# A change to a kernel

A Trainium2 kernel in raw Bass. Each change is traced through the code before it is run; then its result is given, and at the end why.

## The inputs

From the reference program:

~~~python
D_MODEL = 1024
BATCH = 1
SEQ = 256
DEPTH = 2
N_MIXERS = 2
SB_HEADS = 16
SB_HEAD_DIM = D_MODEL // SB_HEADS
Q_BLOCK = 128
RET_HEADS = 8
RET_QK_DIM = D_MODEL // RET_HEADS
RET_V_DIM = 2 * RET_QK_DIM
RET_CHUNK = 128
ROPE_BASE = 10000.0
N_EXPERTS = 16
N_GROUPS = 4
EXPERTS_PER_GROUP = N_EXPERTS // N_GROUPS
TOP_K = 2
D_EXPERT = D_MODEL // 2
N_SB = (DEPTH + 1) // 2
N_RET = DEPTH // 2
DEEPNORM_ALPHA = (2 * DEPTH) ** 0.25
DEEPNORM_BETA = (8 * DEPTH) ** -0.25
LN_EPS = 1e-5
DEPTH_2 = 1
SSM_WIDTH = D_MODEL // 2
SSM_GROUP = 16
SSM_GROUPS = SSM_WIDTH // SSM_GROUP
SSM_STATE = 64
DT_MIN = 1e-3
DT_MAX = 1e-1
ATTN_HEADS = 8
ATTN_KV_HEADS = 2
HEAD_DIM = 64
ATTN_WIDTH = ATTN_HEADS * HEAD_DIM
IDX_HEADS = 8
IDX_DIM = 32
TOPK_MAX = 256
ROPE_THETA = 10000.0
NEG_BIG = -1e30
PEER_HEADS = 8
PEER_KEYS = 128
PEER_EXPERTS = PEER_KEYS * PEER_KEYS
PEER_KEY_DIM = 128
PEER_TOPK = 16
PEER_CHUNK = 128
NORM_EPS = 1e-6
IN_WIDTH = sum(IN_SPLITS)
_drawn_inputs = setup_inputs
def setup_inputs(seed=0):
    out = dict(first_inputs(seed))
    for name, value in second_inputs(seed + 1).items():
        if name != "x":
            out[name + "_2"] = value
    return out
def setup_inputs(seed=0):
    import zlib
    import numpy as np
    out = dict(_drawn_inputs(seed))
    spreads = {}
    factors = {'ret_gn_g': 2.8,
     'a_re_2': 200.0,
     'norm_f_g_2': 22.945,
     'a_im_2': 30.376,
     'log_dt_2': 30.824,
     'b_re_2': 37.92,
     'b_im_2': 37.152,
     'c_re_2': 35.232,
     'c_im_2': 38.168}
    for name, (base, spread) in spreads.items():
        noise = np.random.default_rng([zlib.crc32(name.encode()), seed]).standard_normal(out[name].shape)
        drawn = base * np.exp(spread * noise) if base else spread * noise
        out[name] = __import__('jax').numpy.asarray(drawn.astype(out[name].dtype))
    for name, factor in factors.items():
        out[name] = (out[name] * factor).astype(out[name].dtype)
    return out
~~~

## The kernel

This version passes the check below. Parts that the changes do not touch are left out, as marked.

~~~python
from contextlib import ExitStack
import concourse.bass as bass
import numpy as np
from concourse import mybir
from concourse.alu_op_type import AluOpType as ALU
F32 = mybir.dt.float32
BF16 = mybir.dt.bfloat16
I32 = mybir.dt.int32
F32R = mybir.dt.float32r
U32 = mybir.dt.uint32
ACT = mybir.ActivationFunctionType
AX = mybir.AxisListType
P = 128
T = 256
TT = T // P
D = 1024
KD = D // P
# ... lines 18 to 59 left out
        self.bank = ctx.enter_context(nc.psum_tensor("bank", [P, 8, 512], F32))
# ... lines 61 to 103 left out
    K.fetched = max(K.fetched, upto)
def wait_chunk(pe, K, n):
    pe.wait_ge(K.landed[n % RING], 16 * (n // RING + 1))
def feature_product(pe, K, n, xT, bank0, slot=None, land=None):
    if n is not None:
        slot, land = n % RING, 16 * (n // RING + 1)
    pe.wait_ge(K.landed[slot], land)
    w = K.ring[:, slot, :].rearrange("p (k c) -> p k c", k=KD)
    for c in range(4):
        out = K.bank[:, bank0 + c // 2, (c % 2) * T:(c % 2 + 1) * T]
        for k in range(KD):
            last = pe.matmul(out, w[:, k, c * P:(c + 1) * P], xT[:, k, :], start=(k == 0), stop=(k == KD - 1))
    last.then_inc(K.chunk_used, 1)
def token_product(pe, K, n, xT, banks, cols=COLS, kt=KD, start=True, stop=True):
    wait_chunk(pe, K, n)
    w = K.ring[:, n % RING, 0:kt * cols].rearrange("p (k c) -> p k c", k=kt)
    for tt in range(TT):
        for k in range(kt):
            last = pe.matmul(banks[tt], xT[:, k, tt * P:(tt + 1) * P], w[:, k, :],
                             start=(start and k == 0), stop=(stop and k == kt - 1))
    last.then_inc(K.chunk_used, 1)
class SplitProducts:
    Q = 4
    def __init__(self, K, scope, name, n0, x=None, x_done=False):
        split = lambda n, shape: scope.enter_context(K.nc.sbuf_tensor(f"{name}_{n}", [P] + shape, F32R))
        self.K, self.n0 = K, n0
        self.w_hi, self.w_lo = split("w_hi", [self.Q, KD * P]), split("w_lo", [self.Q, KD * P])
        self.x_done = x_done
        self.x_hi, self.x_lo = x or (split("x_hi", [KD, T]), split("x_lo", [KD, T]))
        self.hi_made, self.lo_made, self.used, self.x_high, self.x_low = (
            K.sem(f"{name}_{s}") for s in ("w_high", "w_low", "w_used", "x_high", "x_low"))
    def quarter(self, n, q, by_columns):
        w = self.K.ring[:, n % RING, :]
        if by_columns:
            return w.rearrange("p (k c) -> p k c", k=KD)[:, :, q * P:(q + 1) * P]
        return w.rearrange("p (q k c) -> p q k c", q=self.Q, k=2)[:, q, :, :]
    def shaped(self, w, q, by_columns):
        return w[:, q, :].rearrange("p (k c) -> p k c", k=KD if by_columns else 2)
    def high_x(self, act):
        act.activation(self.x_hi[:], self.K.hT[:], ACT.Copy).then_inc(self.x_high, 1)
    def low_x(self, dve):
        dve.wait_ge(self.x_high, 1)
        dve.tensor_tensor(self.x_lo[:], self.K.hT[:], self.x_hi[:].bitcast(F32), ALU.subtract).then_inc(self.x_low, 1)
    def high_quarter(self, act, n, q, by_columns):
        if q == 0:
            act.wait_ge(self.K.landed[n % RING], 16 * (n // RING + 1))
        done = self.Q * (n - self.n0) + q
        if done >= self.Q:
            act.wait_ge(self.used, done - self.Q + 1)
        act.activation(self.shaped(self.w_hi, q, by_columns), self.quarter(n, q, by_columns),
                       ACT.Copy).then_inc(self.hi_made, 1)
    def high(self, act, n, by_columns):
        for q in range(self.Q):
            self.high_quarter(act, n, q, by_columns)
    def low(self, pool, n, by_columns):
        for q in range(self.Q):
# ... lines 160 to 175 stand in the diff
        pe.sem_inc(self.K.chunk_used, 1)
    def token_quarter(self, pe, n, q, banks, x=None, part=0, start=True, stop=True):
        x_hi, x_lo = x or (self.x_hi, self.x_lo)
        pe.wait_ge(self.lo_made, self.Q * (n - self.n0) + q + 1)
        high, low = (self.shaped(w, q, False) for w in (self.w_hi, self.w_lo))
        for tt in range(TT):
            for k2 in range(2):
                k, mine = 2 * q + k2, slice(tt * P, (tt + 1) * P)
                pe.matmul(banks[tt], x_hi[:, part + k, mine], high[:, k2, :], start=(start and k == 0), stop=False)
                pe.matmul(banks[tt], x_hi[:, part + k, mine], low[:, k2, :], start=False, stop=False)
                last = pe.matmul(banks[tt], x_lo[:, part + k, mine], high[:, k2, :], start=False, stop=(stop and k == KD - 1))
        last.then_inc(self.used, 1)
    def feature_step(self, pe, n, k, banks):
        if k == 0:
            pe.wait_ge(self.lo_made, self.Q * (n - self.n0 + 1))
        for q in range(self.Q):
            out = self.K.bank[:, banks[q], 0:T]
            high, low = (self.shaped(w, q, True)[:, k, :] for w in (self.w_hi, self.w_lo))
            pe.matmul(out, high, self.x_hi[:, k, :], start=(k == 0), stop=False)
            pe.matmul(out, high, self.x_lo[:, k, :], start=False, stop=False)
            last = pe.matmul(out, low, self.x_hi[:, k, :], start=False, stop=(k == KD - 1))
            if k == KD - 1:
                last.then_inc(self.used, 1)
    def retire(self, pe, n):
        pe.wait_ge(self.used, self.Q * (n - self.n0 + 1))
        pe.sem_inc(self.K.chunk_used, 1)
    def token_product(self, pe, n, banks):
        for q in range(self.Q):
            self.token_quarter(pe, n, q, banks)
        self.retire(pe, n)
def first_buffers(K, scope):
    sb = lambda n, shape, dt=F32: scope.enter_context(K.nc.sbuf_tensor(n, shape, dt))
    K.hT = sb("hT", [P, KD, T])
    K.mod = sb("mod", [P, 3 * D])
    K.ring = sb("ring", [P, RING, CHUNK])
    K.c_row = sb("c_row", [P, D])
    K.mods, K.mod_bias = sb("mods", [P, 4, MODS]), sb("mod_bias", [P, 4, MODS])
    K.ln_cols, K.cols = sb("ln_cols", [P, 2, 4, KD]), sb("cols", [P, 2, KD])
    K.router, K.router_b = sb("router", [P, KD, EXPERTS]), sb("router_b", [P, EXPERTS])
def split_buffers(K, scope):
    K.halves = scope.enter_context(K.nc.sbuf_tensor("halves", [P, 2, KD * T], F32R))
    K.x_hi, K.x_lo = (K.halves[:, i, :].rearrange("p (k t) -> p k t", k=KD) for i in range(2))
class Modulations:
    def __init__(self, K, scope, name, blocks, slots):
        self.K, self.blocks, self.slots = K, blocks, slots
        self.ring = scope.enter_context(K.nc.sbuf_tensor(f"{name}_mod_ring", [P, slots, D], F32))
        self.junk = K.mod[:, D:2 * D].bitcast(BF16).rearrange("p (b k) -> p b k", b=2)
        self.landed = [K.sem(f"{name}_mod_in{i}") for i in range(slots)]
        self.used = K.sem(f"{name}_mod_used")
    def fetch(self, sp, first, last):
        for b in range(first, last):
            if b >= self.slots:
                sp.wait_ge(self.used, b - self.slots + 1)
# ... lines 229 to 245 left out
class GateRow:
    def __init__(self, K, name, row, banks):
        self.K, self.row, self.banks = K, row, banks
        self.column, self.diagonal, self.made, self.taken = (
            K.sem(f"{name}_gate_{s}") for s in ("column", "diagonal", "made", "taken"))
# ... lines 251 to 259 left out
    def tensor(self, pe):
        pe.wait_ge(self.diagonal, KD)
        for i in range(2):
            pe.matmul(self.K.bank[:, self.banks + i, :], self.K.ones_neg, self.diag[:, 4 * i:4 * i + 4, :], start=True,
                      stop=True).then_inc(self.made, 1)
    def scalar_take(self, act):
        for i in range(2):
            act.wait_ge(self.made, i + 1)
            act.activation(self.K.mod[:, 2 * D + i * 512:2 * D + (i + 1) * 512], self.K.bank[:, self.banks + i, :], ACT.Copy,
                           scale=-1.0).then_inc(self.taken, 1)
def occupy(pe, K, bank, times):
    for _ in range(times):
        pe.matmul(K.bank[:, bank, :], K.ident, K.consts[:, 0:4, :], start=True, stop=True)
def turn_tokens(pe, K, h, h_ready, turned):
    for tt in range(TT):
# ... lines 275 to 290 left out
class LayerNorm:
    def __init__(self, K, scope, name, s, split=False, last=False, by_half=False):
        self.K, self.s, self.split, self.last, self.by_half = K, s, split, last, by_half
# ... lines 294 to 299 left out
    def tensor_turn(self, pe, tt, occupied=0):
        occupy(pe, self.K, 6, occupied)
# ... lines 302 to 310 left out
    def scalar_take(self, act, tt):
        K, mine = self.K, slice(tt * P, (tt + 1) * P)
# ... lines 313 to 317 left out
        if self.split:
            act.wait_ge(self.y_made, 2 * TT)
            for half, ready in ((0, self.h_first), (1, self.h_second)):
                act.wait_ge(ready, tt + 1)
                ks = slice(4 * half, 4 * half + 4)
                act.activation(K.x_hi[:, ks, mine], K.hT[:, ks, mine], ACT.Copy).then_inc(self.x_high, 1)
# ... lines 324 to 327 left out
        K, c, s, cols = self.K, self.c, self.s, slice(half * 512, (half + 1) * 512)
# ... lines 329 to 336 left out
        K, c, s = self.K, self.c, self.s
# ... lines 338 to 343 left out
    def vector_take(self, dve, tt):
        K, c, mine = self.K, self.c, slice(tt * P, (tt + 1) * P)
# ... lines 346 to 350 left out
        if self.split:
            for half in range(2):
                dve.wait_ge(self.x_high, 2 * tt + half + 1)
                ks = slice(4 * half, 4 * half + 4)
                c.step(dve.tensor_tensor(K.x_lo[:, ks, mine], K.hT[:, ks, mine], K.x_hi[:, ks, mine].bitcast(F32), ALU.subtract))
# ... lines 356 to 358 left out
def stick_breaking_stage(K):
    nc = K.nc
    n0 = START["sb_in"]
    W = T + P
    act_done, dve_done, q_zeroed, zeroed = (K.sem(f"sb_{s}") for s in ("act_done", "dve_done", "q_zeroed", "v_zeroed"))
    with ExitStack() as stage:
# ... lines 365 to 376 left out
        with ExitStack() as scope, nc.Block() as block:
            products = SplitProducts(K, scope, "sb_in", n0, (K.x_hi, K.x_lo), True)
# ... lines 379 to 393 left out
            def _(pool):
                pool.memset(qz[:], 0.0).then_inc(q_zeroed, 1)
                pool.memset(vz[:], 0.0).then_inc(zeroed, 1)
                products.low(pool, n0, True)
                for k in range(KD):
                    pool.wait_ge(x_high, k + 1)
                    pool.tensor_tensor(K.x_lo[:, k, :], K.hT[:, k, :], K.x_hi[:, k, :].bitcast(F32), ALU.subtract).then_inc(x_low, 1)
                for j in range(1, 6):
                    products.low(pool, n0 + j, j < 4)
            @block.tensor
            def _(pe):
# ... lines 405 to 410 left out
                for k in range(KD):
                    pe.wait_ge(x_low, k + 1)
                    products.feature_step(pe, n0, k, FIRST_BANKS)
                products.retire(pe, n0)
                for j in range(1, 6):
# ... lines 416 to 421 left out
                    if j < 4:
                        products.feature_product(pe, n0 + j, b)
                    else:
                        products.token_product(pe, n0 + j, [K.bank[:, b + tt, :] for tt in range(TT)])
            def empty(eng, i, done):
# ... lines 427 to 431 left out
                for j in range(6):
                    if i == 0 and j < 5:
                        products.high(eng, n0 + j + 1, j + 1 < 4)
# ... lines 435 to 458 left out
            def _(act):
# ... lines 460 to 471 left out
                products.high(act, n0, True)
                act.wait_ge(bias_ready, 1)
                for k in range(KD):
# ... lines 475 to 483 left out
                    act.activation(K.x_hi[:, k, :], K.hT[:, k, :], ACT.Copy).then_inc(x_high, 1)
# ... lines 485 to 593 left out
        with ExitStack() as scope, nc.Block() as block:
# ... lines 595 to 603 left out
            def _(pe):
# ... lines 605 to 623 left out
                occupy(pe, K, 1, 1)
# ... lines 625 to 654 left out
def moe_stage(K, layer):
    nc = K.nc
    name = f"moe{layer}"
    n0, n_end = START[name], next_start(name)
# ... lines 659 to 663 left out
    with ExitStack() as stage:
# ... lines 665 to 689 left out
        Q = 4
# ... lines 691 to 769 left out
        made, spread_w, slot_taken, hot_ready, wide_ready, gathered, slots_h, slots_l, y_low = (
            s_(s) for s in ("made", "spread_w", "slot_taken", "hot_ready", "wide", "gathered", "slots_h", "slots_l", "y_low"))
# ... lines 772 to 780 left out
        def tensor_gathered(pe):
# ... lines 782 to 793 left out
            def spread_hot():
# ... lines 795 to 799 left out
                last.then_inc(made, 1)
# ... lines 801 to 811 left out
            def up_product(i, r, m):
                def product(q, high, low):
                    for k in (2 * q, 2 * q + 1):
# ... lines 815 to 821 left out
                        pe.matmul(K.bank[:, m, :], x_high, high[:, cols], start=(k == 0), stop=False)
                        pe.matmul(K.bank[:, m, :], x_high, low[:, cols], start=False, stop=False)
                        last = pe.matmul(K.bank[:, m, :], x_low, high[:, cols], start=False, stop=(k == KD - 1))
# ... lines 825 to 831 left out
            def down_product(c, e, r):
                def product(q, high, low):
                    x_high, x_low = hid_hi[:, q * P:(q + 1) * P], hid_lo[:, q * P:(q + 1) * P]
                    for x, w, first, final in ((x_high, high, True, False), (x_high, low, False, False), (x_low, high, False, True)):
                        for dh in range(2):
                            last = pe.matmul(K.bank[:, 6 + dh, :], x, w[:, dh * 512:(dh + 1) * 512],
                                             start=(first and r == 0 and q == 0),
                                             stop=(final and r == PER_GROUP - 1 and q == Q - 1))
                    return last
                pe.wait_ge(hid_l, e)
                quarters(c, product)
            def experts(i):
                for r in range(PER_GROUP):
                    e = number(i, r)
                    if r == 0 and i is not None:
                        down_product(chunk(i, -1, 2), PER_GROUP * i + (PER_GROUP - 1), 2)
                    if i is not None or r:
                        pe.wait_ge(silu_done, e)
                    up_product(i, r, 0)
                    if i is None and r == 0:
                        spread_hot()
                    if i is None and r == 1:
                        pe.wait_ge(copied, 1)
                        pe.wait_ge(slot_taken, 1)
                    if i is not None or r:
                        turn_hidden(e)
                    up_product(i, r, 1)
                    if i is None and r == 2:
                        gate.tensor(pe)
                    if r < PER_GROUP - 1 and (i is not None or r):
                        if r == 1 and i is not None:
                            pe.wait_ge(y_low, i + 1)
                        down_product(chunk(i, r, 2), e, (r - 1) % PER_GROUP)
            experts(None)
            for i in range(GROUPS - 1):
                experts(i)
            down_product((LAST_DOWN - 1, 0), EXPERTS - 1, PER_GROUP - 2)
            turn_hidden(EXPERTS)
            down_product((LAST_DOWN, 0), EXPERTS, PER_GROUP - 1)
            pe.wait_ge(gate.taken, 2)
            def scatter(tt, dh, groups):
                for g in groups:
                    for n, half in enumerate((y_hi, y_lo)):
                        last = pe.matmul(K.bank[:, 2 * tt + dh, :], hotT[:, g, tt * P:(tt + 1) * P],
                                         half[:, g, dh * 512:(dh + 1) * 512], start=(g == 0 and n == 0),
                                         stop=(g == GROUPS - 1 and n == 1))
                if g == GROUPS - 1:
                    last.then_inc(norm.y_made, 1)
            for dh in range(2):
                scatter(0, dh, range(GROUPS - 1))
            pe.wait_ge(y_low, GROUPS)
            for dh in range(2):
                scatter(0, dh, (GROUPS - 1,))
            for dh in range(2):
                scatter(1, dh, range(GROUPS))
# ... lines 887 to 892 stand in the diff
                for q in range(Q):
                    if q == 0:
                        act.wait_ge(K.landed[at % RING], 16 * (at // RING + 1) if isinstance(c[1], int) else
                                    16 * (3 * PER_GROUP // RING) * c[2] + 16 * (at // RING + 1))
                    act.wait_ge(q_used, Q * c[1] + (Q * c[0] + q + 1))
                    act.activation(w_hi[:, q, :], K.ring[:, at % RING, q * CHUNK // Q:(q + 1) * CHUNK // Q],
                                   ACT.Copy).then_inc(hi_done, 1)
                    if after and q in after:
                        after[q]()
            def of(i, r, m):
                return chunk(i, r, m) + (i,)
            def hidden_high(e):
                act.wait_ge(turned, e)
                act.activation(hid_hi[:], K.bank[:, 4, :], ACT.Copy).then_inc(hid_h, 1)
            def silu_gate(i, r, e):
                c = chunk(i, r, 0)
                act.wait_ge(q_used, Q * c[1] + (Q * c[0] + 2 * Q))
                if i is not None or r:
                    act.wait_ge(hidden_done, e)
                act.activation(gated_s[:], K.bank[:, 0, :], ACT.Silu).then_inc(silu_done, 1)
            def take(g, done):
                act.wait_ge(q_used, done)
                out = y_hi[:, g, :] if isinstance(g, int) else y_hi[:, bass.ds(g, 1), :].rearrange("p o d -> p (o d)")
                act.activation(out, K.bank[:, 6:8, :].rearrange("p b c -> p (b c)"), ACT.Copy).then_inc(taken, 1)
            for k in range(KD):
                act.wait_ge(gathered, k + 1)
                act.activation(slots_hi[:, k, :], K.bank[:, 2 + k % 6, :], ACT.Copy).then_inc(slots_h, 1)
            def take_hot():
                act.wait_ge(made, 1)
                act.activation(hotT[:].rearrange("p g t -> p (g t)"), K.bank[:, 4:6, :].rearrange("p b c -> p (b c)"),
                               ACT.Copy).then_inc(copied, 1)
            def experts(i):
                for r in range(PER_GROUP):
                    e = number(i, r)
                    if r == 0 and i is not None:
                        high(of(i, -1, 2))
                    if r == 0 and i is None:
                        pass
                    elif r == 1 and i is not None:
                        high(of(i, r, 0), {1: lambda: take(i, Q * 3 * PER_GROUP * i + Q * (3 * PER_GROUP + 3))})
                    elif r == 2 and i is None:
                        high(of(i, r, 0), {q: lambda q=q: gate.scalar_diagonal(act, (2 * q, 2 * q + 1)) for q in range(Q)})
                    elif r == 3 and i is None:
                        high(of(i, r, 0), {0: lambda: gate.scalar_take(act)})
                    else:
                        high(of(i, r, 0))
                    after = {2: lambda: silu_gate(i, r, e)}
                    if i is not None or r:
                        after[1] = lambda: hidden_high(e)
                    else:
                        after[3] = lambda: take_hot()
                    high(of(i, r, 1), after)
                    if r < PER_GROUP - 1 and (i is not None or r):
                        high(of(i, r, 2))
# ... lines 947 to 949 left out
            high((LAST_DOWN - 1, 0, None))
            high((LAST_DOWN, 0, None), {1: lambda: hidden_high(EXPERTS)})
            take(GROUPS - 1, Q * (LAST_DOWN + 2))
        def vector_gathered(dve, c_):
# ... lines 954 to 971 left out
            def take_low(g):
                dve.wait_ge(taken, g + 1)
                high, rest = (y[:, g, :] if isinstance(g, int) else y[:, bass.ds(g, 1), :].rearrange("p o d -> p (o d)")
                              for y in (y_hi, y_lo))
                dve.tensor_tensor(rest, K.bank[:, 6:8, :].rearrange("p b c -> p (b c)"), high.bitcast(F32),
# ... lines 977 to 1022 left out
        def tensor_dense(pe):
# ... lines 1024 to 1038 left out
            last.then_inc(made, 1)
# ... lines 1040 to 1045 left out
            feature_product(pe, K, n0, K.hT, 4)
            feature_product(pe, K, n0 + 1, K.hT, 6)
            pe.wait_ge(silu_done, 2)
            feature_product(pe, K, n0 + 2, K.hT, 4)
            pe.wait_ge(prod_done, 2)
            feature_product(pe, K, n0 + 3, K.hT, 6)
# ... lines 1052 to 1054 left out
            with pe.Fori(0, LOOPS) as i:
                for r in range(2):
# ... lines 1057 to 1060 left out
                    feature_product(pe, K, None, K.hT, 4, slot[0], land[0])
                    pe.wait_ge(prod_done, 4 * i + (4 + 2 * r))
                    feature_product(pe, K, None, K.hT, 6, slot[1], land[1])
# ... lines 1064 to 1090 left out
        def vector_dense(dve, c):
# ... lines 1092 to 1107 left out
            dve.wait_ge(made, 1)
# ... lines 1109 to 1116 left out
        with nc.Block() as block:
# ... lines 1118 to 1144 left out
            def _(pe):
# ... lines 1146 to 1157 left out
                occupy(pe, K, 0, 4)
# ... lines 1159 to 1164 left out
                if norm.last:
                    occupy(pe, K, 4, 10)
# ... lines 1167 to 1261 left out
def retention_stage(K):
    nc = K.nc
    n0 = START["ret_in"]
# ... lines 1265 to 1272 left out
    with ExitStack() as stage:
# ... lines 1274 to 1278 left out
        x_hi = sb("x_hi", [P, 2 * KD, T], F32R)
        with ExitStack() as early:
            decay = sb("decay", [P, RET_HEADS, 2 * P], scope=early)
        x_lo = sb("x_lo", [P, 2 * KD, T], F32R)
        opened = sb("opened", [P, 2, TT, COLS])
        products = SplitProducts(K, stage, "ret_all", n0, (K.x_hi, K.x_lo), True)
# ... lines 1285 to 1301 left out
        def banks_of(j):
            return 2 * j % 6 if j < 4 else 2 * ((j + 1) % 2)
        def source(j, i):
            return K.bank[:, banks_of(j) + i, :]
        with nc.Block() as block:
            @block.sync
            def _(sp):
                sp.dma_start(pos, K.A["positions"].to_broadcast([P, T])).then_inc(pos_in, 16)
                sp.dma_start(freq[:], K.A["inv_freq"]).then_inc(pos_in, 16)
                sp.dma_start(decay[:], K.A["decay"]).then_inc(small_in, 16)
                sp.dma_start(rows, K.A["ret_gn_g"].to_broadcast([P, 2 * D])).then_inc(gn_in, 16)
                for j in range(CH):
                    if j + 1 in FOLDS:
                        mods.fetch(sp, *FOLDS[j + 1])
                    fetch_chunks(sp, K, n0 + j + 1 + RING)
                    if j == 9:
                        sp.wait_ge(centred, RET_HEADS)
                        affine_rows(sp, K, 1, g_row, b_row, rows_in)
            @block.gpsimd
            def _(pool):
                for j in range(CH):
                    products.low(pool, n0 + j, j < 4)
            @block.tensor
            def _(pe):
                def swap(n):
                    pe.wait_ge(act_done if n % 2 == 0 else dve_done, n // 2 + 1)
                    if n >= 2:
                        pe.wait_ge(rotated, n - 1)
                    pe.matmul(K.bank[:, 6 + n % 2, :], K.swap128, qkT[:, 2 * n:2 * n + 2, :], start=True,
                              stop=True).then_inc(swapped, 1)
                def scores(h):
                    pe.wait_ge(rotated, 5 + h // 2)
                    if h >= 1:
                        pe.wait_ge(decayed, h)
                    qT, kT = qkT[:, h, :], qkT[:, KD + h, :]
                    pe.matmul(K.bank[:, 4, 0:T], kT[:, 0:P], qT, start=True, stop=True)
                    pe.matmul(K.bank[:, 4, T:W], kT[:, P:T], qT[:, P:T], start=True, stop=True).then_inc(s_made, 1)
                def values(h):
                    if h >= 1:
                        pe.wait_ge(o_copied, h)
                    pe.wait_ge(decayed, h + 1)
                    pe.wait_ge(act_done, 5 + h // 2)
                    pe.wait_ge(dve_done, 5 + h // 2)
                    s = s_b[:, h % 2, :]
                    pe.matmul(K.bank[:, 5, 0:RET_V], s[:, 0:P], v[:, h, 0, :], start=True, stop=True)
                    pe.matmul(K.bank[:, 5, RET_V:], s[:, P:T], v[:, h, 0, :], start=True, stop=False)
                    pe.matmul(K.bank[:, 5, RET_V:], s[:, T:W], v[:, h, 1, :], start=False, stop=True).then_inc(o_made, 1)
                def turn_pair(p):
                    for h in (2 * p, 2 * p + 1):
                        pe.wait_ge(out_ready, h + 1)
                        if p:
                            pe.wait_ge(x_low, h - 1)
                        else:
                            pe.wait_ge(o_copied, RET_HEADS)
                        for half in range(2):
                            for tt in range(TT):
# ... lines 1358 to 1368 stand in the diff
                for j in range(4, 12):
                    evacuated = 2 if j == 4 else j - 1
                    pe.wait_ge(act_done, evacuated)
                    pe.wait_ge(dve_done, min(evacuated, 8))
                    for i, h in enumerate(heads_of(j)):
                        scores(h)
                        products.token_quarter(pe, n0 + j, i, [source(j, tt) for tt in range(TT)])
                        values(h)
                    for q in range(len(heads_of(j)), products.Q):
                        products.token_quarter(pe, n0 + j, q, [source(j, tt) for tt in range(TT)])
                        if q == 2 and pair_of(j) is not None:
                            turn_pair(pair_of(j))
                    products.retire(pe, n0 + j)
                    if j == 4:
                        swap(6)
                        swap(7)
                for j in range(12, CH):
                    dh, part = divmod(j - 12, 2)
                    if part == 0:
                        pe.wait_ge(act_done, 11 + dh)
                    for q in range(products.Q):
                        if q % 2 == 0:
                            pe.wait_ge(x_low, 4 * part + q + 2)
                        products.token_quarter(pe, n0 + j, q, [K.bank[:, 2 * (1 - dh) + tt, :] for tt in range(TT)],
                                               (x_hi, x_lo), part * KD, start=(part == 0), stop=(part == 1))
                        if q == 2 and pair_of(j) is not None:
                            turn_pair(pair_of(j))
                        if q == 0 and j == 14:
                            gate.tensor(pe)
                    products.retire(pe, n0 + j)
                    if part:
                        pe.sem_inc(norm.y_made, TT)
                pe.wait_ge(gate.taken, 2)
                occupy(pe, K, 4, 5)
                for tt in range(TT):
                    norm.tensor_turn(pe, tt)
                router_logits(pe, K, norm, 0)
                occupy(pe, K, 1, 1)
                router_logits(pe, K, norm, 1)
            @block.scalar
            def _(act):
                def copy_values(h):
                    act.wait_ge(o_made, h + 1)
                    act.activation(o[:, :, h, :], K.bank[:, 5, :].rearrange("p (t e) -> p t e", t=TT),
                                   ACT.Copy).then_inc(o_copied, 1)
                def deviations(group):
                    act.wait_ge(var_ready, group + 1)
                    hs = slice(4 * group, 4 * group + 4)
                    act.activation(std[:, hs, :], mv[:, hs, :, 1], ACT.Sqrt, bias=eps[:]).then_inc(std_ready, 1)
                def high_pair(p):
                    for h in (2 * p, 2 * p + 1):
                        act.wait_ge(turned, h + 1)
                        act.activation(x_hi[:, 2 * h:2 * h + 2, :], K.bank[:, 4 + h % 2, :].rearrange("p (k t) -> p k t", k=2),
                                       ACT.Copy).then_inc(x_high, 1)
                products.high(act, n0, True)
                act.wait_ge(turns_ready, 1)
                act.activation(trig, trig, ACT.Sin, scale=TWO_PI).then_inc(trig_ready, 1)
                for j in range(CH):
# ... lines 1427 to 1433 left out
                    for q in range(products.Q):
                        if j + 1 < CH:
                            products.high_quarter(act, n0 + j + 1, q, j + 1 < 4)
# ... lines 1437 to 1461 left out
            def _(dve):
# ... lines 1463 to 1513 left out
                def low_pair(p):
                    for h in (2 * p, 2 * p + 1):
                        dve.wait_ge(x_high, h + 1)
                        ks = slice(2 * h, 2 * h + 2)
                        dve.tensor_tensor(x_lo[:, ks, :], K.bank[:, 4 + h % 2, :].rearrange("p (k t) -> p k t", k=2),
                                          x_hi[:, ks, :].bitcast(F32), ALU.subtract).then_inc(x_low, 1)
# ... lines 1520 to 1576 left out
def rms_norm_turn_stage(K, name, gain, before=None, load=None, room=None, out=None):
# ... lines 1578 to 1629 left out
        self.K = K
# ... lines 1631 to 1672 left out
def second_mixer_stage(K, S, queries):
# ... lines 1674 to 1715 left out
    with nc.Block() as block:
# ... lines 1717 to 1758 left out
        def _(pe):
# ... lines 1760 to 1904 left out
                for k in range(4):
                    last = pe.matmul(K.bank[:, bank, :], xT[:, k, own(tt)], w[:, k, dh * 512:(dh + 1) * 512], start=(k == 0),
                                     stop=(k == 3))
                return last
            def ssm_up(g):
                if g == 0:
                    pe.wait_ge(y_ready, 1)
                    wait_chunk(pe, K, n_ssm)
                if g < 2:
                    pe.wait_ge(group_taken, 9 + g)
                else:
                    pe.wait_ge(ssm_taken, g - 1)
                upward(n_ssm, S.yT, g // 2, g % 2, 6 + g % 2).then_inc(K.chunk_used if g == 3 else ssm_made, 1)
            glu(0)
            glu(1)
            logits(0)
            logits(1)
            for i in range(len(units) + 2):
                if 1 <= i < len(units) - 1:
                    logits(i + 1)
                if 1 <= i <= len(units):
                    turn(i - 1)
                if i >= 2:
                    values(i - 2)
                if i == 0:
                    gate_half(8, n_last, 0)
                    gate_half(8, n_last, 1)
                if 1 <= i <= 2:
                    gate_half(9, n_last, i - 1)
                if 3 <= i < 7:
                    ssm_up(i - 3)
            def attn_up(tt, dh):
                if tt == 0 and dh == 0:
                    wait_chunk(pe, K, n_attn)
                pe.wait_ge(o_copied, 4 * tt + 4)
                pe.wait_ge(pT_ready, len(units))
                if tt == 1:
                    pe.wait_ge(ssm_taken, 3 + dh)
                upward(n_attn, S.yaT, tt, dh, 4 + 2 * tt + dh).then_inc(K.chunk_used if tt and dh else attn_made, 1)
            def turn_mixed(tt):
                for half in range(2):
                    pe.wait_ge(m_ready, 2 * tt + half + 1)
                    for k in range(4 * half, 4 * half + 4):
                        last = pe.transpose(K.bank[:, 4 + 2 * tt + half, k % 4 * P:(k % 4 + 1) * P],
                                            gates[:, 0, tt, k * P:(k + 1) * P], K.ident)
                    last.then_inc(m_turned, 1)
            def project_out(tt, dh):
                if tt == 0:
                    wait_chunk(pe, K, n_out + dh)
                pe.wait_ge(m_taken, 2 * tt + 2)
                pe.wait_ge(l_used if tt else o_copied, len(units))
                w = K.ring[:, (n_out + dh) % RING, :].rearrange("p (k c) -> p k c", k=KD)
                for k in range(KD):
                    last = pe.matmul(K.bank[:, 2 * tt + dh, :], K.hT[:, k, own(tt)], w[:, k, :], start=(k == 0), stop=(k == KD - 1))
                last.then_inc(K.chunk_used if tt == 1 else out_made, 1)
            def turn_normed(tt):
                for half in range(2):
                    pe.wait_ge(hn_ready, 2 * tt + half + 1)
                    for k in range(4 * half, 4 * half + 4):
                        last = pe.transpose(K.bank[:, 4 + 2 * tt + half, k % 4 * P:(k % 4 + 1) * P], hn[:, tt, k * P:(k + 1) * P],
                                            K.ident)
                    last.then_inc(hn_turned, 1)
            attn_up(0, 0)
            attn_up(0, 1)
            attn_up(1, 0)
            turn_mixed(0)
            attn_up(1, 1)
            project_out(0, 0)
            turn_mixed(1)
# ... lines 1974 to 1981 stand in the diff
                for j in range(first, last):
                    act.activation(tab(j, j + 1, 1), S.steps[:].unsqueeze(1), ACT.Copy, scale=C(7)[:, j:j + 1]).then_inc(turns_made, 1)
            def tables(b):
                first, last = TABLE_BATCHES[b]
                act.wait_ge(frac_made, b + 1)
                act.activation(tab(first, last, 0), tab(first, last, 1), ACT.Abs).then_inc(abs_made, 1)
                act.wait_ge(abs_made, b + 1)
                act.activation(tab(first, last, 0), tab(first, last, 0), ACT.Sin, scale=-TWO_PI,
                               bias=S.quarter[:]).then_inc(tab_done, 1)
                act.activation(tab(first, last, 1), tab(first, last, 1), ACT.Sin, scale=TWO_PI).then_inc(tab_done, 1)
            def take_unit(i):
                n, q = i // 4, i % 4
                if q == 3:
                    act.wait_ge(K.chunk_used, n_in + n + 1)
                else:
                    act.wait_ge(unit_made, 3 * n + q + 1)
                to = (S.uT[:, q, :] if n == 0 else S.qT[:, q, :] if n == 1 else
                      (kT[:, 0, :], S.qiT[:, 0, :], S.qiT[:, 1, :], kT[:, 1, :])[q])
                act.activation(to, K.bank[:, UNIT_BANKS[q], 0:T], ACT.Copy).then_inc(unit_taken, 1)
            def take_short(tt):
                if tt == 0:
                    act.wait_ge(zeroed, 3)
                    act.wait_ge(short_made, 1)
                else:
                    act.wait_ge(K.chunk_used, n_in + 4)
                v = K.bank[:, tt, :]
                act.activation(S.vz[:, 0, tt, 0:64], v[:, 0:64], ACT.Copy)
                act.activation(S.vz[:, 1, tt, 64:P], v[:, 64:P], ACT.Copy)
                act.activation(S.wi[:, tt, :], v[:, P:136], ACT.Copy, scale=IDX_SCALE).then_inc(unit_taken, 1)
            def take_gate(g, n, place, function):
                if g % 2:
                    act.wait_ge(K.chunk_used, n + 1)
                else:
                    act.wait_ge(group_made, (1, 2, 3, 5)[(0, 2, 4, 8).index(g)])
                if g == 0:
                    act.wait_ge(s_ready, 8)
                act.activation(gates[:, place // 2, g % 2, place % 2 * COLS:(place % 2 + 1) * COLS], K.bank[:, 6 + g % 2, :],
                               function).then_inc(group_taken, 1)
            def relu(n):
                if n == 0:
                    act.wait_ge(s_ready, 10)
                act.wait_ge(idx_made, n + 1)
                if n >= 2:
                    act.wait_ge(score_ready, n - 1)
                w = (n // 4 + 1) * P
                act.activation(rel[:, n % 2, :, 0:w], K.bank[:, n % 2, :].rearrange("p (h s) -> p h s", h=2)[:, :, 0:w],
                               ACT.Relu).then_inc(relu_done, 1)
            act.wait_ge(S.par_in, 48)
            act.activation(C(0), S.par[:, 2, :], ACT.Exp).then_inc(angle_done, 1)
            act.wait_ge(angle_ready, 1)
            act.activation(C(2), C(1), ACT.Exp).then_inc(angle_done, 1)
            act.wait_ge(angle_ready, 2)
            act.activation(S.col[:, 12:14, :], S.col[:, 6:8, :], ACT.Sin, scale=TWO_PI).then_inc(angle_done, 1)
# ... lines 2035 to 2114 left out
            def high_normed(n):
                act.wait_ge(hn_turned, n + 1)
                tt, half = n // 2, n % 2
                act.activation(queries.x_hi[:, 4 * half:4 * half + 4, own(tt)],
                               K.bank[:, 4 + n, :].rearrange("p (k t) -> p k t", k=4), ACT.Copy).then_inc(hn_high, 1)
            queries.high(act, queries.n0, True)
# ... lines 2121 to 2129 left out
        def _(dve):
# ... lines 2131 to 2350 left out
            def low_normed(n):
# ... lines 2352 to 2354 left out
                c.step(dve.tensor_tensor(queries.x_lo[:, ks, own(tt)], K.bank[:, 4 + n, :].rearrange("p (k t) -> p k t", k=4),
                                         queries.x_hi[:, ks, own(tt)].bitcast(F32), ALU.subtract))
# ... lines 2357 to 2379 left out
class ValueRoom:
    def __init__(self, K):
        self.K = K
    def row(self, scope, name, dt, width=D, side="right"):
        return scope.enter_context(self.K.nc.sbuf_tensor(f"peer_{name}", [P, width], dt, side=side))
# ... lines 2385 to 2394 left out
class ExpertKeys:
    HALVES = 3
    FIRST_LOWS = 1
    def __init__(self, K, stage, route):
        nc, self.K_A = K.nc, K.A
        self.H = stage.enter_context(nc.sbuf_tensor("H", [P, PK, T], F32))
        self.sel = stage.enter_context(nc.sbuf_tensor("sel", [P, 3, TT, P], F32))
        with ExitStack() as later:
            row = lambda n, w=D, dt=F32R: later.enter_context(nc.sbuf_tensor(f"peer_{n}", [P, w], dt))
            low, _, high = row("v_lo0"), row("v_slot2", D, F32), row("v_hi0")
            self.v_halves, self.gate_halves = (low, high), (row("gate_hi0", T), row("gate_lo0", T))
# ... lines 2406 to 2417 left out
        self.u_hi, self.u_lo = (route.enter_context(nc.sbuf_tensor(f"peer_{n}", [P, self.HALVES, KD // 2, PK], F32R))
                                for n in ("u_hi", "u_lo"))
        self.u_in = [nc.alloc_semaphore(f"peer_u_in{i}") for i in range(U_SLOTS)]
        self.hi_made, self.lo_made = (nc.alloc_semaphore(f"peer_{n}") for n in ("u_hi", "u_lo"))
# ... lines 2422 to 2425 left out
    def first_high(self, act):
        for m in range(self.HALVES):
            act.wait_ge(self.u_in[m // 2], 16)
            act.activation(self.u_hi[:, m, :, :], self.source(m), ACT.Copy).then_inc(self.hi_made, 1)
    def first_low(self, pool):
        for m in range(self.FIRST_LOWS):
            pool.wait_ge(self.hi_made, m + 1)
            pool.tensor_tensor(self.u_lo[:, m, :, :], self.source(m), self.u_hi[:, m, :, :].bitcast(F32),
                               ALU.subtract).then_inc(self.lo_made, 1)
def peer_query_stage(K, S, products, scores, first):
# ... lines 2436 to 2438 left out
    with ExitStack() as stage, nc.Block() as block:
        qT = S.first_tables[:].rearrange("p (h t) -> p h t", t=T)
        @block.sync
        def _(sp):
            fetch_chunks(sp, K, CHUNKS)
            sp.wait_ge(products.used, 4 * products.Q)
# ... lines 2445 to 2447 left out
        def _(pe):
            for j in range(4):
                products.feature_product(pe, n_wq + j, 2 * j)
# ... lines 2451 to 2464 left out
        def _(pool):
            for j in range(1, 4):
                products.low(pool, n_wq + j, True)
            first.first_low(pool)
        @block.scalar
        def _(act):
            for j in range(4):
                if j < 3:
                    products.high(act, n_wq + j + 1, True)
# ... lines 2474 to 2493 left out
def peer_stage(K, first, scores, scores_scope, h_hi, h_lo, h_scope, over, stage, route, out):
    nc = K.nc
    s_ = lambda s: K.sem(f"peer_{s}")
    u_in, hi_made, lo_made, H, sel, u, u_hi, u_lo = (first.u_in, first.hi_made, first.lo_made, first.H, first.sel, first.u,
# ... lines 2498 to 2535 left out
    with nc.Block() as block:
        @block.sync
        def _(sp):
            with sp.Fori(0, (PK - U_SLOTS) // U_SLOTS) as g:
                for i in range(U_SLOTS):
                    sp.wait_ge(lo_made, 2 * U_SLOTS * g + 2 * (i + 1))
                    sp.dma_start(u[:, i, :, :], K.A["peer_u"][g * U_SLOTS + (U_SLOTS + i)]).then_inc(u_in[i], 16)
            for n in range((PK - U_SLOTS) // U_SLOTS * U_SLOTS + U_SLOTS, PK):
                sp.wait_ge(lo_made, 2 * (n - U_SLOTS + 1))
# ... lines 2545 to 2548 left out
            sp.wait_ge(lo_made, 2 * PK)
# ... lines 2550 to 2566 left out
        def _(pe):
            pe.sem_inc(halves_used, HALVES)
            def tile(n, i, freed, count):
                pe.wait_ge(freed, count)
                out = K.bank[:, i, 0:T]
                for half in range(2):
                    pe.wait_ge(lo_made, 2 * n + (half + 1))
# ... lines 2574 to 2626 left out
        def _(pool):
            def low(n, i, land, halves=range(2)):
                pool.wait_ge(u_in[i], land)
                for half in halves:
                    pool.wait_ge(hi_made, 2 * n + (half + 1))
                    b = (2 * i + half) % HALVES
                    pool.tensor_tensor(u_lo[:, b, :, :], u[:, i, KD // 2 * half:KD // 2 * (half + 1), :],
                                       u_hi[:, b, :, :].bitcast(F32), ALU.subtract).then_inc(lo_made, 1)
# ... lines 2635 to 2642 left out
        def _(act):
# ... lines 2644 to 2649 left out
            def high(n, i, land, gated):
                act.wait_ge(u_in[i], land)
                for half in range(max(HALVES - 2 * n, 0) if isinstance(n, int) else 0, 2):
                    act.wait_ge(halves_used, 2 * n + (half + 1))
                    b = (2 * i + half) % HALVES
                    act.activation(u_hi[:, b, :, :], u[:, i, KD // 2 * half:KD // 2 * (half + 1), :],
                                   ACT.Copy).then_inc(hi_made, 1)
                if not (isinstance(n, int) and n == 0):
                    gelu(n - 1, (i - 1) % U_SLOTS, gated)
            early_tiles(act, lambda n, i, land: high(n, i, land, False), peeled=1)
            high(EARLY, 0, 16 * (EARLY // U_SLOTS + 1), False)
# ... lines 2661 to 2663 left out
            for n in range(EARLY + 1, EARLY + U_SLOTS):
                high(n, n % U_SLOTS, 16 * (n // U_SLOTS + 1), True)
            with act.Fori(EARLY // U_SLOTS + 1, TURNS) as g:
                for i in range(U_SLOTS):
                    high(g * U_SLOTS + i, i, 16 * g + 16, True)
            for n in range(TURNS * U_SLOTS, PK):
                high(n, n % U_SLOTS, 16 * (n // U_SLOTS + 1), True)
# ... lines 2671 to 2679 left out
            act.wait_ge(lo_made, 2 * (PK - 2))
# ... lines 2681 to 2700 left out
        def _(dve):
# ... lines 2702 to 2784 left out
            for r in range(LOOP, PK - EARLY):
# ... lines 2786 to 2788 left out
                if r == UNITS - 1:
                    dve.wait_ge(lo_made, 2 * (PK - 1))
# ... lines 2791 to 2818 left out
        K = Core(nc, ctx, inputs)
# ... lines 2820 to 2885 left out
    before = np.exp((n + 1.0 + P - 1.0 - m) * lg)
# ... lines 2887 to 2960 left out
~~~

## The check

Each version is built for the chip and then run in the instruction-level simulator with its race detector on. The run must end, and the outputs must be finite and agree with the reference within bounds. A version can fail by a data race, a semaphore race, a deadlock, NaN or inf, wrong values, a read of memory that it has not written, or a refusal by the build. The simulator fills memory that was never written with NaN and refuses most reads of bytes that still belong to an earlier tile.

## Change 1, to the kernel above

~~~diff
--- before.py
+++ after.py
@@ -160,16 +160,23 @@
             pool.wait_ge(self.hi_made, self.Q * (n - self.n0) + q + 1)
             pool.tensor_tensor(self.shaped(self.w_lo, q, by_columns), self.quarter(n, q, by_columns),
                                self.shaped(self.w_hi, q, by_columns).bitcast(F32), ALU.subtract).then_inc(self.lo_made, 1)
-    def feature_product(self, pe, n, bank0):
+    def feature_product(self, pe, n, bank0, lows_last=False):
         if not self.x_done:
             pe.wait_ge(self.x_low, 1)
         for q in range(self.Q):
-            pe.wait_ge(self.lo_made, self.Q * (n - self.n0) + q + 1)
+            made = self.Q * (n - self.n0) + q + 1
             out = self.K.bank[:, bank0 + q // 2, (q % 2) * T:(q % 2 + 1) * T]
             high, low = (self.shaped(w, q, True) for w in (self.w_hi, self.w_lo))
+            if lows_last:
+                pe.wait_ge(self.hi_made, made)
+                for k in range(KD):
+                    pe.matmul(out, high[:, k, :], self.x_hi[:, k, :], start=(k == 0), stop=False)
+                    pe.matmul(out, high[:, k, :], self.x_lo[:, k, :], start=False, stop=False)
+            pe.wait_ge(self.lo_made, made)
             for k in range(KD):
-                pe.matmul(out, high[:, k, :], self.x_hi[:, k, :], start=(k == 0), stop=False)
-                pe.matmul(out, high[:, k, :], self.x_lo[:, k, :], start=False, stop=False)
+                if not lows_last:
+                    pe.matmul(out, high[:, k, :], self.x_hi[:, k, :], start=(k == 0), stop=False)
+                    pe.matmul(out, high[:, k, :], self.x_lo[:, k, :], start=False, stop=False)
                 last = pe.matmul(out, low[:, k, :], self.x_hi[:, k, :], start=False, stop=(k == KD - 1))
             last.then_inc(self.used, 1)
         pe.wait_ge(self.used, self.Q * (n - self.n0 + 1))
@@ -887,6 +894,7 @@
             if not norm.last:
                 for tt in range(TT):
                     norm.tensor_turn(pe, tt, 6 * tt)
+                occupy(pe, K, 0, 3)
         def scalar_gathered(act):
             def high(c, after=None):
                 at = n0 + c[0]
@@ -1358,11 +1366,12 @@
                                 last = pe.transpose(K.bank[:, 4 + h % 2, half * T + tt * P:half * T + (tt + 1) * P],
                                                     o[:, tt, h, half * P:(half + 1) * P], K.ident)
                         last.then_inc(turned, 1)
+                occupy(pe, K, 4, 1)
                 for j in range(4):
                     if j == 3:
                         pe.wait_ge(act_done, 1)
                         pe.wait_ge(dve_done, 1)
-                    products.feature_product(pe, n0 + j, banks_of(j))
+                    products.feature_product(pe, n0 + j, banks_of(j), lows_last=(j == 0))
                     if j >= 1:
                         swap(2 * (j - 1))
                         swap(2 * (j - 1) + 1)
@@ -1974,8 +1983,10 @@
             project_out(0, 1)
             project_out(1, 0)
             project_out(1, 1)
-            for tt in range(TT):
-                turn_normed(tt)
+            turn_normed(0)
+            occupy(pe, K, 0, 2)
+            turn_normed(1)
+            occupy(pe, K, 0, 2)
         @block.scalar
         def _(act):
             def turns(first, last):
~~~

### Trace

1. The diff, hunk by hunk.
- `feature_product` gains `lows_last`. When set, each quarter q waits `hi_made`, runs the 16 matmuls on `w_hi` (with `x_hi`, `x_lo`), then waits `lo_made` and runs the 8 matmuls on `w_lo`.
- `tensor_gathered`: `occupy(pe, K, 0, 3)` after both `norm.tensor_turn` calls, only if not `norm.last`. Bank 0, no semaphore.
- Retention: `occupy(pe, K, 4, 1)` before the first product. Bank 4, no semaphore.
- Retention: `lows_last=(j == 0)` for chunk n0.
- Second mixer: `turn_normed(0)`, two matmuls into bank 0, `turn_normed(1)`, two matmuls into bank 0.

2. Default path of `feature_product`. With `lows_last=False`, `made` equals the old expression, the first `if` is skipped, and each k issues high·x_hi, high·x_lo, low·x_hi as before. Callers in `stick_breaking_stage` and `peer_query_stage` get the old instruction sequence.

3. Readiness of the weights with `lows_last`. n = n0, so `made` is 1, 2, 3, 4 for q = 0..3. The writer is `high_quarter`: `act.activation(self.shaped(self.w_hi, q, ...)...).then_inc(self.hi_made, 1)`. The increment sits on the producing activation, and ScalarE is strict FIFO, so `hi_made` ≥ q+1 means quarters 0..q of `w_hi` are landed. `hi_made` has one incrementing engine and it only rises; a second waiter beside GpSimd consumes nothing. No wait can be met by a different increment.

4. Are `w_lo` reads still guarded? `pe.wait_ge(self.lo_made, made)` stands before the second k loop, which holds the only `low[:, k, :]` operand. The GpSimd subtract increments `lo_made` on completion. Guarded for q=0 (≥1) through q=3 (≥4).

5. Could `x_hi`/`x_lo` be unready, now that PE begins earlier than `lo_made`? `products` for retention is built with `(K.x_hi, K.x_lo), True`. Those halves are written by `LayerNorm.scalar_take` and `vector_take`, in the preceding stage's block. Chunk n0's own `lo_made` was incremented by a GpSimd subtract that reads only the ring and `w_hi`, so the old wait never ordered `x_lo` against VectorE; the block boundary did. The printed retention writes go to the separate local `x_hi`/`x_lo` with `2 * KD` columns. The earlier start therefore loses no protection.

6. Slot reuse of `w_hi`. For chunk n0+1, `high_quarter` has done = 4+q and waits `used` ≥ q+1. `used` is incremented by `last`, which is the k=7 low matmul of quarter q, after all 16 high matmuls of that quarter. Matmuls complete in program order, so `used` = 1 covers every read of quarter 0, for q=3 likewise at 4. GpSimd overwrites `w_lo` quarter q only after the corresponding new `hi_made`, itself behind `used`.

7. Accumulation bits. n0 writes banks 0 and 1: q=0 in bank 0 columns 0..255, q=1 in columns 256..511, q=2 and 3 in bank 1. A `start` clears bits over the whole 2 KiB bank in the quadrants written. For q=0, the order is k=0 start, 15 accumulating highs, 8 accumulating lows, stop at k=7; then q=1's start clears the bits. Is q=0 still open then? Its lows are issued before q=1 enters the loop, so nothing is added to it later. The 24 terms are the same as before; only the fp32 summation order differs. That is a rounding-level change in q projections.

8. Deadlock possibility. PE waits `hi_made` 1..4; ScalarE runs `products.high(act, n0, True)` first, waiting only on `landed`, since done = 0..3 is below 4 and skips the `used` wait. GpSimd waits the same `hi_made`, not PE. No cycle, and `used` still totals 4, so the final `wait_ge(self.used, 4)` and `chunk_used` increment are unchanged.

9. Retention `occupy(pe, K, 4, 1)`. The matmul takes `K.ident` (128×128) and `K.consts[:, 0:4, :]`, 512 fp32 columns, exactly one bank: the same operands as the existing `occupy(pe, K, 4, 5)` in this function. Next PE write to bank 4 is chunk 2 (`banks_of(2)` = 4), opened by start=True, so the filler is overwritten rather than added to. Who reads bank 4 early? Readers of chunk 2, scores and turned pairs need increments from PE instructions after the filler, and matmuls complete in order. The leading ScalarE work touches the ring, `w_hi` and `trig`; the first VectorE lines are left out. The previous stage's readers of bank 4 lie before the block boundary.

10. MoE `occupy(pe, K, 0, 3)`. Bank 0 holds token tile 0, half 0 of the scatter (`2 * tt + dh` = 0). Could the norm still be reading it? The h of tile 0 is normalised over all 1024 columns, so its turn needs data derived from banks 0 and 1; the filler follows the turns of both tiles. The wait inside `tensor_turn` is in left-out lines, as are VectorE's reads. As for the turned banks: the existing `occupy(pe, self.K, 6, occupied)` runs 6 times between the turns of tile 0 and tile 1, so tile 0's result is not in bank 6. Might a turned result sit in bank 0, still being read by `scalar_take`? At tile 0's turn, banks 2 and 3 hold tile 1's y, and banks 4 and up are free. Retention puts y in the same banks 0..3 and issues `occupy(pe, K, 4, 5)` just before turning, consistent with turns in the upper four. No printed line puts a turned result into bank 0. Also, `take` and `take_low` read banks 6 and 7, and ScalarE's last `Silu` of bank 0 precedes the scatter through the hidden chain.

11. Second mixer. `project_out(tt, dh)` writes bank `2 * tt + dh`; bank 0 is tile 0, half 0. `turn_normed(0)` waits `hn_ready` ≥ 1 and then ≥ 2. RMS normalisation of tile 0 needs the sum over the whole row, so both halves of the output in banks 0 and 1 feed `hn` before the first `hn_ready`. The filler comes after that wait on the same PE stream, so the collision rule of the Trainium skill's PSUM page, which keeps two engines off one bank and quadrant, is kept for those reads. A separate later read of bank 0 for the residual would break it, but those VectorE lines are left out and none is printed.

12. The second pair of fillers follows `turn_normed(1)`, whose destinations are banks 6 and 7. `high_normed(n)` and `low_normed` read `K.bank[:, 4 + n, :]`, n = 0..3, so banks 4..7 and never 0. The next user of bank 0 is `products.feature_product(pe, n_wq + j, 2 * j)` with j=0 in a later block, with start=True. `attn_up` used banks 4..7 and values were copied before `project_out`, so no old bank 0 reader from attention remains: `pe.wait_ge(l_used if tt else o_copied, len(units))`.

13. Operand life. `K.ident` is read by `turn_normed` itself. `K.consts` is read by `occupy` across stages; its allocation is in left-out lines, and no printed line overwrites it. No fp32r or dtype combination is new. No SBUF or PSUM allocation is added.

14. Weighing. The product reorder is closed by `wait_ge(self.hi_made, made)` before highs and `wait_ge(self.lo_made, made)` before lows. The riskiest new access is the bank 0 filler between the two normed turns, closed in the printed code by `pe.wait_ge(hn_ready, 2 * tt + half + 1)` at value 2; the residual doubt is an unseen reader of bank 0. Rounding drift from the new order should stay tiny. The forecast is that the version passes.

Verdict before the run: it passes the check (chance of passing: 90 in 100).

### Result

The version passed the check. It also gave the right result on a Trainium2 chip.

## Why change 1 passed

A near version failed with a data race:

~~~text
PsumBankConflict: PSUM bank conflict (core 0): PE WRITE(bank) and the earlier DVE READ(bank) both use PSUM bank 1, partitions 0-31, and nothing orders them: the earlier instruction is DVE instruction #1384 and engine PE is only synchronized with DVE instructions through #1381.
Prior Instruction I-12497 : DVE TensorTensor wait:S[mix_out_made]>=2 out=[dt.float32@x_set+512:[[2048, 128], [1, 512]]] in=[dt.float32@x_set+512:[[2048, 128], [1, 512]], dt.float32@bank_set+512:[[4096, 128], [1, 512]]] op=AluOpType.add  update:S[mix_x_added]++1
[cut]
~~~

From that version to this one:

~~~diff
--- before.py
+++ after.py
@@ -1968,5 +1968,4 @@
                 last.then_inc(K.chunk_used if tt == 1 else out_made, 1)
             def turn_normed(tt):
-                occupy(pe, K, 1, 2)
                 for half in range(2):
                     pe.wait_ge(hn_ready, 2 * tt + half + 1)
@@ -1985,6 +1984,8 @@
             project_out(1, 0)
             project_out(1, 1)
-            for tt in range(TT):
-                turn_normed(tt)
+            turn_normed(0)
+            occupy(pe, K, 0, 2)
+            turn_normed(1)
+            occupy(pe, K, 0, 2)
         @block.scalar
         def _(act):
~~~

The place most easily broken is a filler written to a bank that VectorE still reads for the residual. `project_out(0, 0)` and `project_out(0, 1)` leave tile 0's product in banks 0 and 1, and nothing in `project_out(1, 0)` or `project_out(1, 1)` waits for those reads.

The near version put `occupy(pe, K, 1, 2)` at the top of `turn_normed`, before `pe.wait_ge(hn_ready, 2 * tt + half + 1)`. The message shows the result: DVE instruction #1384 (I-12497), waiting `mix_out_made` >= 2, adds the block at `bank_set+512` (bank 1) to `x_set`, while PE is synchronized only through #1381.

In this version the first filler follows the whole of `turn_normed(0)`, so PE has passed `hn_ready` >= 1 and >= 2. The normed row of tile 0 needs the residual sums of both halves, hence the reads of banks 0 and 1. The lines that set `hn_ready` are not printed, but the clean run agrees. The second filler stands later on the same queue.

The move also changes the bank from 1 to 0; no version with only the position changed is shown. The rule is the message's bank conflict, and the PSUM page has the same one: two engines must be kept apart per bank and quadrant.

The split product holds by `pe.wait_ge(self.hi_made, made)` before the high matmuls and `pe.wait_ge(self.lo_made, made)` before the low ones.

The trace in hindsight. The forecast was right. Step 11 decided it: the filler in bank 0 comes after `hn_ready` has reached 2, and that value depends on both halves of tile 0's output. Steps 3, 4 and 6 close the split product from printed lines.

Step 11 rested on unprinted VectorE lines; its doubt about a later residual read of bank 0 is settled by the clean run, and the message shows the neighbouring read of bank 1 to be the residual add. Step 10 inferred the order of the norm and the places of the turned tiles from left-out lines, and step 13 the life of `K.consts`. Step 9 left the first VectorE lines open. The pass finds no fault in any of them.

To carry over. When a dummy matmul is added to keep TensorE busy, find the last ScalarE or VectorE read or write of its target bank and check that TensorE has already passed a wait that covers that access; a wait placed just after the filler does not protect it.
